# A change to a kernel

A Trainium2 kernel in Tile. Each change is traced through the code before it is run; then its result is given, and at the end why.

## The inputs

From the reference program:

~~~python
D_MODEL = 1024
BATCH = 1
SEQ = 128
DEPTH = 1
DEC_BATCH = 1
DEC_SEQ = 1024
PAST_LEN = 128
GRID_W = 64
MIX_WIDTH = D_MODEL
LRU_WIDTH = MIX_WIDTH // 2
LRU_BLOCKS = 8
LRU_BLOCK_W = LRU_WIDTH // LRU_BLOCKS
LRU_CONV_WIDTH = 4
LRU_CONV_PAD_LEFT = 2
LRU_C = 8.0
RET_WIDTH = MIX_WIDTH - LRU_WIDTH
RET_HEADS = 4
RET_HEAD_DIM = RET_WIDTH // RET_HEADS
RET_CHUNK = 128
IN_WIDTH = 2 * LRU_WIDTH + 4 * RET_WIDTH
FFN_HIDDEN = ((8 * D_MODEL // 3 + 127) // 128) * 128
FFN_CONV_WIDTH = 3
N_MOD = 6
EPS = 1e-6
kernel_name = 'hymba_rglru_retention_convffn_dit_step'
~~~

The reference program's inputs, by name, type and shape:

~~~text
x_prompt: float32 [1, 128, 1024]
x_sample: float32 [1, 1024, 1024]
state_lru_fw: float32 [1, 1, 512]
state_lru_bw: float32 [1, 1, 512]
state_ret_fw: float32 [1, 1, 4, 128, 128]
state_ret_bw: float32 [1, 1, 4, 128, 128]
c: float32 [1, 1024]
c_ctx: float32 [1024]
norm1_w: float32 [1, 1024]
w_mod: float32 [1, 1024, 6144]
b_mod: float32 [1, 6144]
w_in: float32 [1, 1024, 3072]
lru_conv_w: float32 [1, 4, 512]
lru_conv_b: float32 [1, 512]
lru_wa_fw: float32 [1, 8, 64, 64]
lru_ba_fw: float32 [1, 512]
lru_wx_fw: float32 [1, 8, 64, 64]
lru_bx_fw: float32 [1, 512]
lru_lambda_fw: float32 [1, 512]
lru_wa_bw: float32 [1, 8, 64, 64]
lru_ba_bw: float32 [1, 512]
lru_wx_bw: float32 [1, 8, 64, 64]
lru_bx_bw: float32 [1, 512]
lru_lambda_bw: float32 [1, 512]
ret_decay_fw: float32 [1, 4]
ret_decay_bw: float32 [1, 4]
ret_gn_w: float32 [1, 512]
w_out: float32 [1, 1024, 1024]
norm2_w: float32 [1, 1024]
ffn_w_gate: float32 [1, 1024, 2816]
ffn_w_up: float32 [1, 1024, 2816]
ffn_conv_w: float32 [1, 3, 3, 2816]
ffn_conv_b: float32 [1, 2816]
ffn_w_down: float32 [1, 2816, 1024]
final_norm_w: float32 [1024]
~~~

## The kernel

This version passes the check below. Parts that the changes do not touch are left out, as marked.

~~~python
import numpy as np
import concourse.bass as bass
import concourse.tile as tile
from concourse import mybir
F32 = mybir.dt.float32
F32R = mybir.dt.float32r
BF16 = mybir.dt.bfloat16
AF = mybir.ActivationFunctionType
ALU = mybir.AluOpType
MUL, ADD, SUB = ALU.mult, ALU.add, ALU.subtract
D = 1024
T = 1152
NB = 3
BW = 384
NT = 9
KD = 8
LW = 512
FH = 2816
NF = 22
EPS = 1e-6
U = T
P_N1, P_N2, P_CW, P_CB, P_GB, P_LAM, P_H0, P_GN = 0, 8, 16, 32, 36, 52, 385, 68
P_BM, P_FW, P_FB, P_NE, P_DL, P_C, P_BG = 72, 104, 302, 324, 352, 353, 369
NP = 393
AFTER = 'x2'
SEQ = 'm0 x4 x5 w0 m1 m2 w1 m3 x6 m4 w2 m5 m6 m7 x7 w3 x8 e x0 x1 x2'
RC, XS, BO = (1, 6), 9, (1, 2, 0)
WARM, NU, DSQ, M0 = 12, 14, 9, 8
XN, HLP, C0, CD, ET = ((0, 6), (1, 3)), (1, 1, 2), 6, 2, 5
PA, PB = (), (0, 2, 4, 6)
SHL = {(0, 4): (0,), (0, 5): (1,), (0, 6): (2,), (0, 7): (3,), (1, 0): (4,), (1, 1): (5,), (1, 2): (6,), (1, 3): (7,)}
TORD = (1, 2, 3, 0, 4, 5, 6, 7, 8)
DVE_SHIFT = (0, 1, 2, 3, 4, 5, 6, 7)
ORDER = ("L0 R0 L0 R0 R0 L0 R0 R0 L0 R0 L1 R1 R1 L1 R1 R1 L1 R1 R1 L1 "
         "R2 R2 L2 R2 R2 L2 R2 R2 L2 R3 R3 R3 R3 L3 R3 R3 L3 L2 L3 L3")
FIRST = (0, 12, 16, 8)
class Rot:
    def __init__(self, views):
        self.v, self.i = views, -1
    def __call__(self):
        self.i += 1
        return self.v[self.i % len(self.v)]
def body(tc, I, O):
    nc = tc.nc
    V, S, G, PE, Q = nc.vector, nc.scalar, nc.gpsimd, nc.tensor, nc.sync
    from contextlib import ExitStack
    ctx = ExitStack()
    with ctx:
        cp_ = ctx.enter_context(tc.tile_pool(name="cst", bufs=1))
        wp = ctx.enter_context(tc.tile_pool(name="wp", bufs=1))
        hp = ctx.enter_context(tc.tile_pool(name="hp", bufs=16))
        pp = ctx.enter_context(tc.tile_pool(name="pp", bufs=1, space=bass.MemoryType.PSUM))
        dp = ctx.enter_context(tc.tile_pool(name="dp", bufs=1, space=bass.MemoryType.DRAM))
        ps = pp.tile([128, 8, 512], F32, name="ps")
        ysc = dp.tile([NT, KD, 128, 128], F32, name="ysc")
        x2sc = dp.tile([NT, 128, D], F32, name="x2sc")
        rvec = dp.tile([2, 4, 128], F32, name="rvec")
        tvec = dp.tile([4, 256], F32, name="tvec")
        mrow = dp.tile([2, 2, D], F32, name="mrow")
        def new(n):
            uid[0] += 1
            return cp_.tile([128, n], F32, name="c%d" % uid[0])
        uid = [0]
        ident, par = new(128), new(NP)
        silu_c, Ac1, Bc1, Ac2, Bc2 = (new(16) for _ in range(5))
        rcol, ecol = new(28), new(28)
        negsp, halfsp = new(8), new(8)
        stat, mh = new(32), new(8)
        nlru, b1c, gcol, mc = new(8), new(16), new(16), new(56)
        def wr():
            return wp.tile([128, 1024], F32, name="wr", tag="wr", bufs=4)
        def wh():
            return wp.tile([128, 1024], F32R, name="wh", tag="wh", bufs=3)
        def wl():
            return wp.tile([128, 1024], F32R, name="wl", tag="wl", bufs=3)
        def wg():
            return wp.tile([128, 1024], F32, name="wg", tag="g", bufs=2)
        def wt():
            return wp.tile([128, 1024], F32, name="wt", tag="wt", bufs=2)
        def ht_(n=U, dt=F32R, name="h"):
            return hp.tile([128, n], dt, name=name, tag="h")
        pj = tc.tile_pool(name="pj", bufs=1)
        pq = pj.__enter__()
        def u_(name, n=U, dt=F32):
            return pq.tile([128, n], dt, name=name, tag="u", bufs=NU)
        def t_(name, n, bufs):
            return pq.tile([128, n], F32, name=name, tag=name, bufs=bufs)
        def pc(o, n=1):
            return par[:, o:o + n]
        hh = [ht_(U + 2, name="hh") for _ in range(KD)]
        hl = [ht_(U + 2, name="hl") for _ in range(KD)]
        def b3(v):
            return v.rearrange("p (b n) -> p b n", b=NB)
        def psg(b0):
            return ps[:, b0:b0 + NB, 0:BW]
        gb = Rot([0, 3])
        sbk = Rot([6, 7])
        def mm(out, l, r, start, stop):
            PE.matmul(out, l, r, start=start, stop=stop, skip_group_check=True)
        after = None
        def prep(src, n=1024, new=None):
            with tc.high_priority(offset=PREP):
                raw, h, l = (a()[:, :n] for a in new or (wr, wh, wl))
                with tc.issue_after(after) if after else ExitStack():
                    Q.dma_start(raw, src)
                S.activation(h, raw, AF.Copy)
                G.tensor_tensor(l, raw, h.bitcast(F32), SUB)
            return h, l
        def cols(b, shift):
            return slice(b * BW, (b + 1) * BW) if not shift else slice(0 if b == 0 else 2 + b * BW, 2 + (b + 1) * BW)
        def gemm_T(b0, w, xh, xl, shift=False):
            h, l = (a.rearrange("p (k m) -> p k m", m=128) for a in w)
            nk = len(xh)
            for k in range(nk):
                for i, (a, x) in enumerate(((h, xh), (h, xl), (l, xh))):
                    for b in range(NB):
                        o = slice(2 if shift and b else 0, BW + 2 if shift else BW)
                        mm(ps[:, b0 + b, o], a[:, k, :], x[k][:, cols(b, shift)],
                           k == 0 and i == 0, k == nk - 1 and i == 2)
        def row_load(c, new):
            row = new()[0:1, :]
            S.dma_start(row, I["crow"][:, c * D:(c + 1) * D])
            return row
        def silu_row(row, dst):
            S.activation(row, row, AF.Silu)
            G.partition_broadcast(dst, row)
            return dst
        xt, msc, msh = {}, {}, {}
        def x_load(t):
            n = len(xt)
            xt[t] = u_("xt", D) if 3 <= n < 6 or n == 8 else wg() if n % 6 < 2 else wr()
            return Q.dma_start(xt[t], I["x"][t * 128:(t + 1) * 128])
        def mod_load(k):
            msc[k] = u_("msc", D)
            return Q.dma_start(msc[k], I["wm"][0, k])
        def shift_load(k):
            msh[k] = wr()
            return S.dma_start(msh[k], I["wms"][k])
        crow = [wt() for c in range(2)]
        zero = t_("msk", BW, 1)
        V.memset(zero, 0.0)
        for _ in range(WARM):
            mm(ps[:, 0, :BW], zero[:, 0:128], zero, True, True)
        S.dma_start(par, I["par"])
        rows = [row_load(c, lambda: u_("row", D)) for c in (1, 0)]
        silu_row(rows[0], crow[1])
        S.dma_start(ident, I["ident"])
        x_load(3 * BO[0])
        V.memset(ecol, float(np.e))
        V.memset(mh, -0.5)
        S.activation(silu_c, pc(P_C, 16), AF.Silu)
        def x_norm(t):
            ss, rs = stat[:, t:t + 1], stat[:, 16 + t:17 + t]
            if t < DSQ:
                S.activation(mj(), xt[t], AF.Square, accum_out=ss)
            else:
                V.scalar_tensor_tensor(mj(), xt[t], 1.0, xt[t], MUL, MUL, accum_out=ss)
            V.tensor_scalar(ss, ss, 1.0 / D, EPS, MUL, ADD)
            G.tensor_tensor(rs, ss, mh[:, 0:1], ALU.pow)
            if t < XS:
                V.tensor_scalar(xt[t], xt[t], rs, None, MUL)
            else:
                S.activation(xt[t], xt[t], AF.Copy, scale=rs)
        def mj():
            return pq.tile([128, D], BF16, name="mj")
        def decays():
            sm = t_("am", BW, 1)
            lamdec = pc(P_LAM, 16)
            na, y, s, s2, p = (sm[:, 16 * i:16 * i + 16] for i in range(1, 6))
            V.tensor_scalar(na, lamdec, -1.0, None, MUL)
            V.tensor_tensor(na, na, lamdec, ALU.min)
            G.tensor_tensor(y, ecol[:, 0:16], na, ALU.pow)
            V.tensor_scalar(s, y, 2.0, None, ADD)
            V.reciprocal(s, s)
            V.tensor_tensor(s, s, y, MUL)
            V.tensor_tensor(s2, s, s, MUL)
            V.tensor_scalar(p, s2, 1.0 / 15.0, None, MUL)
            for n in (13, 11, 9, 7, 5, 3):
                V.scalar_tensor_tensor(p, p, 1.0 / n, s2, ADD, MUL)
            V.scalar_tensor_tensor(p, p, 1.0, s, ADD, MUL)
            V.tensor_scalar(na, lamdec, -1.0, 0.0, MUL, ALU.max)
            V.scalar_tensor_tensor(p, p, 2.0, na, MUL, ADD)
            V.tensor_scalar(negsp, p[:, 0:8], -8.0, None, MUL)
            V.tensor_scalar(halfsp, p[:, 0:8], 4.0, None, MUL)
            return p
        p = decays()
        def cond(v, k):
            return v.rearrange("p (c k) -> p c k", c=2)[:, :, k]
        def mod_dot(dst, k, raw, rows, junk, pin=False, cs=(1, 0), pool=()):
            for c in cs:
                if c in pool:
                    G.tensor_tensor(raw, raw, rows[c], MUL)
                    S.activation(raw, raw, AF.Copy, accum_out=dst[:, 8 * c + k:8 * c + k + 1])
                    continue
                i = V.scalar_tensor_tensor(junk if c == 1 else raw, raw, 1.0, rows[c], MUL, MUL,
                                           accum_out=dst[:, 8 * c + k:8 * c + k + 1])
                if pin and c == 1:
                    tc.keep_in_program_order(i)
        V.tensor_scalar(b1c[:, 0:8], pc(P_BM, 8), 1.0, None, ADD)
        V.tensor_scalar(b1c[:, 8:16], pc(P_BM + 24, 8), 1.0, None, ADD)
        tb4 = Rot([4, 5, 6, 7])
        def scale(k, c):
            mod_dot(Ac1, k, msc[k], crow, mj(), cs=(c,), pool=(0,) if k in PA else ())
            a = Ac1[:, 8 * c + k:8 * c + k + 1]
            V.tensor_scalar(a, a, b1c[:, k:k + 1], pc(P_N1 + k), ADD, MUL)
        def shift(k):
            if k in DVE_SHIFT:
                mod_dot(Bc1, k, msh[k], crow, mj(), pool=(0,) if k in PB else ())
                sh = cond(Bc1, k)
            else:
                b = tb4()
                for j in range(KD):
                    mm(ps[0:2, b, 0:128], silu_c[:, 2 * j:2 * j + 2], msh[k][:, j * 128:(j + 1) * 128], j == 0, j == 7)
                row = t_("sf", 128, 2)
                S.activation(row[0:2, :], ps[0:2, b, 0:128], AF.Copy)
                b = tb4()
                PE.transpose(ps[:, b, 0:2], row[0:2, :], ident[0:2, 0:2])
                sh = ps[:, b, 0:2]
            bm = pc(P_BM + 8 + k)
            S.activation(hh[k][:, 0:2], sh, AF.Identity, bias=bm)
            V.scalar_tensor_tensor(hl[k][:, 0:2], sh, bm, hh[k][:, 0:2].bitcast(F32), ADD, SUB)
        def front(k, i):
            blk = BO[i]
            if i == 0:
                scale(k, 1)
            bt = tb4()
            for j in range(3):
                PE.transpose(ps[:, bt, j * 128:(j + 1) * 128], xt[3 * blk + j][:, k * 128:(k + 1) * 128], ident)
            o = 2 + blk * BW
            for c, lo, hi in ((0, 0, 128), (1, 128, BW)) if blk == 0 else ((1, 0, BW),):
                sc = Ac1[:, 8 * c + k:8 * c + k + 1]
                h = hh[k][:, o + lo:o + hi]
                a = S.activation(h, ps[:, bt, lo:hi], AF.Copy, scale=sc)
                with tc.issue_after(a.ins):
                    for j in SHL.get((i, k), ()):
                        shift_load(j)
                if (k % 2 if HLP[i] == 2 else HLP[i]):
                    if c == 0 or blk:
                        th = t_("kb", BW, 2)
                    S.activation(th[:, lo:hi], ps[:, bt, lo:hi], AF.Copy, scale=sc)
                    G.tensor_tensor(hl[k][:, o + lo:o + hi], th[:, lo:hi], h.bitcast(F32), SUB)
                else:
                    V.scalar_tensor_tensor(hl[k][:, o + lo:o + hi], ps[:, bt, lo:hi], sc, h.bitcast(F32), MUL, SUB)
            if i == 0 and k == ET:
                for dst in [d for v in early.values() for d in v]:
                    V.tensor_copy(dst[:, 0:1], Ac1[:, 8 + k:9 + k])
            if i == 0 and 0 <= k - CD < C0:
                scale(k - CD, 0)
            if i == 1:
                if k >= C0:
                    scale(k, 0)
                shift(k)
        def m_const(i, kind, c, src):
            d = mc[:, 2 * i:2 * i + 2]
            S.activation(d, src, AF.Copy, scale=128.0 ** -0.5 if kind == "k" else 1.0)
            if kind != "x":
                return [d]
            e = mc[:, 48 + 2 * c:50 + 2 * c]
            V.tensor_scalar(e, d, pc(P_CW + 8 + c), pc(P_CB + c), MUL, ADD)
            return [e, d]
        def m_func(kind, c):
            f = {"l": AF.Gelu_apprx_tanh, "g": AF.Silu}.get(kind, AF.Identity)
            sc = 128.0 ** -0.5 if kind == "k" else 1.0
            return ((f, pc(P_CW + 8 + c)), (f, 1.0)) if kind == "x" else ((f, sc),)
        PREP = 0
        wf = []
        def wf_load(p):
            wf.append(prep(I["wfirst"][p], new=None if p < 3 else [lambda dt=dt: u_("wf", D, dt) for dt in (F32, F32R, F32R)]))
        def gemm_first(k, blk):
            h, l = (v.rearrange("p (k j m) -> p k j m", k=2, j=4)[:, k % 2] for v in wf[k // 2])
            sl = cols(blk, True)
            for j in range(4):
                for i, (w, x) in enumerate(((h, hh), (h, hl), (l, hh))):
                    mm(ps[:, j, 2 if blk else 0:BW + 2], w[:, j], x[k][:, sl], k == 0 and i == 0, k == KD - 1 and i == 2)
        early = {}
        for a in SEQ.split():
            if a == "e":
                for i, kind in zip(FIRST, "xkvq"):
                    early[i] = [u_(kind + "0") for _ in range(2 if kind == "x" else 1)]
                continue
            ld = {"w": wf_load, "m": mod_load, "s": shift_load, "x": x_load}[a[0]](int(a[1]))
            after = ld.ins if a == AFTER else after
        with tc.high_priority(offset=300):
            for j in range(3):
                x_norm(3 * BO[0] + j)
        front(0, 0)
        silu_row(rows[1], crow[0])
        evac = []
        for n, blk in enumerate(BO):
            for k in range(KD):
                if k < KD - 1:
                    front(k + 1, n)
                elif n < 2:
                    front(0, n + 1)
                gemm_first(k, blk)
                if (n, k) in XN:
                    for j in range(3):
                        x_norm(3 * BO[n + 1] + j)
                if (n, k) == RC:
                    ne = pc(P_NE, 28).rearrange("p (i h) -> p i h", h=4)
                    rc = rcol.rearrange("p (i h) -> p i h", h=4)
                    V.scalar_tensor_tensor(rc[:, 0:3], ne[:, 0:3], -1.0, p[:, None, 8:12].to_broadcast([128, 3, 4]), MUL, MUL)
                    V.scalar_tensor_tensor(rc[:, 3:7], ne[:, 3:7], -1.0, p[:, None, 12:16].to_broadcast([128, 4, 4]), MUL, MUL)
                    tc.keep_in_program_order(G.tensor_tensor(rcol, ecol, rcol, ALU.pow))
            for j, (i, kind) in enumerate(zip(FIRST, "xkvq")):
                cs = m_const(i, kind, 0, ps[:, j, 0:2]) if blk == 0 else None
                for e, (dst, (f, sc)) in enumerate(zip(early[i], m_func(kind, 0))):
                    if blk:
                        ev = S.activation(dst[:, blk * BW:(blk + 1) * BW], ps[:, j, 2:BW + 2], AF.Copy, scale=sc)
                    else:
                        S.activation(dst[:, 0:128], ps[:, j, 2:130], f, bias=cs[e][:, 0:1], scale=sc)
                        S.activation(dst[:, 128:BW], ps[:, j, 130:BW + 2], f, bias=cs[e][:, 1:2], scale=sc)
                        V.tensor_scalar(dst[:, BW:], dst[:, BW:], cs[e][:, 1:2], None, ADD)
            evac.append(ev.ins)
        vec = t_("sf", 128, 2)[:, 0:16]
        V.tensor_scalar(vec[:, 0:4], rcol[:, 4:8], pc(P_DL), None, ADD)
        V.tensor_copy(vec[:, 4:8], rcol[:, 12:16])
        V.tensor_copy(vec[:, 8:12], rcol[:, 0:4])
        V.tensor_copy(vec[:, 12:16], rcol[:, 16:20])
        b = sbk()
        PE.transpose(ps[0:16, b, 0:128], vec, ident)
        vrow = t_("so", 128, 1)
        V.tensor_copy(vrow[0:16, :], ps[0:16, b, 0:128])
        for i in range(2):
            Q.dma_start(tvec[:, i * 128:(i + 1) * 128], vrow[4 * i:4 * i + 4, :])
            Q.dma_start(rvec[i], vrow[8 + 4 * i:12 + 4 * i, :])
        def mtile(i, kind, c):
            if i in early:
                return early[i]
            dst = [u_(kind) for _ in range(2 if kind == "x" else 1)]
            w = prep(I["win"][i])
            g = gb()
            gemm_T(g, w, hh, hl, True)
            cs = m_const(i, kind, c, ps[:, g, 0:2])
            for e, (d, (f, sc)) in enumerate(zip(dst, m_func(kind, c))):
                S.activation(d[:, 0:128], ps[:, g, 2:130], f, bias=cs[e][:, 0:1], scale=sc)
                S.activation(d[:, 128:BW], ps[:, g, 130:BW + 2], f, bias=cs[e][:, 1:2], scale=sc)
                S.activation(b3(d)[:, 1:], ps[:, g + 1:g + NB, 2:BW + 2], f, bias=cs[e][:, 1:2], scale=sc)
            return dst
        def mod_bg(m, k, dst, rows, junk, raw, pin=False):
            with tc.issue_after(after) if after and m < 4 else ExitStack():
                Q.dma_start(raw, I["wm"][m, k])
            mod_dot(dst, k, raw, rows, junk, pin)
        def mod_gate(g, grow):
            for c in range(2):
                v = gcol[:, 8 * c:8 * c + 8]
                V.tensor_tensor(v, v, pc(P_BG + 8 * g, 8), ADD)
            b = sbk()
            PE.transpose(ps[0:16, b, 0:128], gcol, ident)
            S.activation(grow[0:16, 0:128], ps[0:16, b, 0:128], AF.Copy)
            Q.dma_start(mrow[g].rearrange("c (k n) -> (c k) n", n=128), grow[0:16, 0:128])
        todo = [(m, k) for m in (1, 2, 3) for k in range(KD)]
        def mod_step():
            if not todo:
                return
            m, k = todo.pop(0)
            with tc.high_priority(offset=PREP):
                mod_bg(m, k, (Bc2, Ac2, gcol)[m - 1], crow, mj(), wg(), True)
            if m == 1:
                V.tensor_scalar(cond(Bc2, k), cond(Bc2, k), pc(P_BM + 16 + k), None, ADD)
            elif m == 2:
                V.tensor_scalar(cond(Ac2, k), cond(Ac2, k), b1c[:, 8 + k:9 + k], pc(P_N2 + k), ADD, MUL)
        def lru(c):
# ... lines 364 to 374 left out
            gw = [a.rearrange("p (g m) -> p g m", m=128) for a in wgt]
            def gate(i, dst):
                g = gb()
                gemm_T(g, (gw[0][:, i, :], gw[1][:, i, :]), [xh], [xl])
                S.activation(b3(dst), psg(g), AF.Sigmoid, bias=pc(P_GB + 4 * i + c))
# ... lines 380 to 415 left out
        def ret(h):
            RK, = mtile(12 + h, "k", h)
            yield
            RV, = mtile(16 + h, "v", h)
            yield
            RVN, RSB, RSF = (u_(n) for n in ("rvn", "rsb", "rsf"))
# ... lines 422 to 430 left out
            SB, SF = (v[:, 0:1024].rearrange("p (c e) -> p c e", e=128) for v in (RSB, RSF))
# ... lines 432 to 471 left out
            RQ, = mtile(8 + h, "q", h)
            yield
            RG, = mtile(20 + h, "g", h)
            yield
            for blk in range(3):
# ... lines 477 to 513 left out
                Q.dma_start(ysc[3 * blk:3 * blk + 3, 2 * h + 1].rearrange("t p i -> p t i"),
                            RG[:, sl].rearrange("p (t i) -> p t i", i=128))
            yield
        gens = {"LR"[i] + str(c): f(c) for c in range(4) for i, f in enumerate((lru, ret))}
        for i, g in enumerate(ORDER.split()):
            PREP = 500 if i >= 10 else 100
            next(gens[g])
            if i >= M0:
                mod_step()
            if 4 not in early:
                early[4] = mtile(4, "l", 0)
        assert not todo
        Q.dma_start(O["nlru"], nlru)
        mod_gate(0, t_("so", 128, 1))
        g1 = [wg(), wg()]
        pj.__exit__(None, None, None)
        fp = ctx.enter_context(tc.tile_pool(name="fp", bufs=1))
        h2 = [fp.tile([128, KD, U], F32R, name="h2%d" % i) for i in range(2)]
# ... lines 532 to 534 left out
        Y = {}
        def y_load(t, part):
            if part == 0:
                Y[t] = (wh(), wl())
            y, (h, l) = wr(), Y[t]
            sl = slice(0, 768) if part == 0 else slice(768, 1024)
            ks = slice(0, 6) if part == 0 else slice(6, 8)
            Q.dma_start(y[:, sl].rearrange("p (k i) -> p k i", i=128), ysc[t, ks].rearrange("k p i -> p k i"))
            S.activation(h[:, sl], y[:, sl], AF.Copy)
            V.tensor_tensor(l[:, sl], y[:, sl], h[:, sl].bitcast(F32), SUB)
        def wo_prep(k):
            raw = wr()
            Q.dma_start(raw, I["wout"][k])
            S.activation(woh[k], raw, AF.Copy)
            G.tensor_tensor(wol[k], raw, woh[k].bitcast(F32), SUB)
        def nat(pair, xh, xl, w_h, w_l, first, last, hs=(0, 1)):
            for h in hs:
                for i, (a, w) in enumerate(((xh, w_h), (xh, w_l), (xl, w_h))):
                    mm(ps[:, pair + h, :], a, w[:, h * 512:(h + 1) * 512], first and i == 0, last and i == 2)
        def y_mm(t, k, pair):
            h, l = Y[t]
            sl = slice(k * 128, (k + 1) * 128)
            nat(pair, h[:, sl], l[:, sl], woh[k], wol[k], k == 0, k == KD - 1)
        def post(t, pair):
# ... lines 559 to 571 left out
            ht = fp.tile([128, KD, 128], F32, name="ht", tag="ht")
# ... lines 573 to 612 left out
        A = [(ht_(name="ah"), ht_(name="al")) for _ in range(2)]
# ... lines 614 to 635 left out
        def ffn_up(n):
            cva = cvs[n % 2]
            w = prep(I["wffn"][n, 1])
            g = 3
            gemm_T(g, w, h2h, h2l)
            with tc.high_priority(offset=150):
                V.tensor_tensor(b3(cva), b3(cva), psg(g), MUL)
            ah, al = A[n % 2] if n < NF - 1 else (h2h[0], h2l[0])
            S.activation(ah, cva, AF.Copy)
            V.tensor_tensor(al, cva, ah.bitcast(F32), SUB)
            return ah, al
        pf = Rot([6, 3, 0, 6, 3, 6, 0, 6, 0])
        AA = {}
        def down_mm(t, pair, n, w, first, last, hs=(0, 1)):
            ah, al = AA[n]
            sl = slice(t * 128, (t + 1) * 128)
            nat(pair, ah[:, sl], al[:, sl], w[0], w[1], first, last, hs)
        def hv(v):
            return v.rearrange("p (h n) -> p h n", h=2)
        def ffn_down(n):
            w = prep(I["wdown"][n])
            for t in range(NT):
                pair = pf()
                down_mm(t, pair, n, w, True, True)
                if n == 0:
                    V.tensor_copy(hv(acc[t]), ps[:, pair:pair + 2, :])
                else:
                    with tc.high_priority(offset=150):
                        V.tensor_tensor(hv(acc[t]), hv(acc[t]), ps[:, pair:pair + 2, :], ADD)
# ... lines 665 to 670 left out
        for n in range(2, NF):
# ... lines 672 to 676 left out
            if n == 2:
                crow2 = [silu_row(row_load(c, wr), wt()) for c in range(2)]
            if 3 <= n < 11:
                mod_bg(4, n - 3, gcol, crow2, fp.tile([128, D], BF16, name="mj2", tag="ht"), wr())
            if n == 11:
                mod_gate(1, wt())
                g2 = [wg(), wg()]
                for c in range(2):
                    Q.dma_start(g2[c], mrow[1, c:c + 1].to_broadcast([128, D]))
        fnw = wt()
        Q.dma_start(fnw, I["fnw"].to_broadcast([128, D]))
        def last_prep(n, h, l, fold):
            raw = wr()
            Q.dma_start(raw, I["wdown"][n])
            if fold:
                V.tensor_tensor(raw, raw, g2[1], MUL)
            S.activation(h, raw, AF.Copy)
            (G if fold else V).tensor_tensor(l, raw, h.bitcast(F32), SUB)
            return h, l
        def x2_add(t):
            x2 = wr()
            Q.dma_start(x2, x2sc[t])
            G.tensor_tensor(acc[t], acc[t], g2[0 if t == 0 else 1], MUL)
            G.tensor_tensor(acc[t], acc[t], x2, ADD)
# ... lines 701 to 730 left out
        tiles = TORD
# ... lines 732 to 738 left out
_OUTS = {"yp": (128, D), "ys": (1024, D), "nlru": (128, 8), "nret_fw": (4, 128, 128), "nret_bw": (4, 128, 128)}
def _pack(inputs):
    f = {k: np.asarray(v, dtype=np.asarray(v).dtype) for k, v in inputs.items()}
    col = lambda a, n: np.asarray(a).reshape(n, 128).T
    d = {}
    d["x"] = np.concatenate([f["x_prompt"][0], f["x_sample"][0]], 0)
    par = np.zeros((128, NP), np.float32)
    def put(o, a):
        par[:, o:o + a.shape[1]] = a
    put(P_N1, col(f["norm1_w"][0], 8))
    put(P_N2, col(f["norm2_w"][0], 8))
    put(P_CW, col(f["lru_conv_w"][0], 16))
    put(P_CB, col(f["lru_conv_b"][0], 4))
    for i, n in enumerate(("lru_ba_fw", "lru_bx_fw", "lru_ba_bw", "lru_bx_bw")):
        put(P_GB + 4 * i, col(f[n][0], 4))
    for i, s in enumerate(("fw", "bw")):
# ... lines 755 to 758 left out
    bm = f["b_mod"][0].reshape(6, D)
# ... lines 760 to 764 left out
    ne = np.stack([p + 1, 127 - p, 0 * p + 128, p + 1, 128 - p, p, 0 * p + 128], 1)
    put(P_NE, np.repeat(ne, 4, axis=1))
    par[127, P_DL] = 1.0
    for i, m in enumerate((2, 5)):
        put(P_BG + 8 * i, col(bm[m], 8))
    put(P_C, np.stack([col(f["c_ctx"], 8), col(f["c"][0], 8)], 2).reshape(128, 16))
    d["par"] = par
    d["ident"] = np.eye(128, dtype=np.float32)
    wm = f["w_mod"][0].reshape(D, 6, 8, 128).transpose(1, 2, 3, 0)
    d["wm"] = wm[[1, 3, 4, 2, 5]]
    d["wms"] = f["w_mod"][0].reshape(8, 128, 6, 8, 128)[:, :, 0].transpose(2, 1, 0, 3).reshape(8, 128, 1024)
    d["wms"] = np.stack([wm[0][k] if k in DVE_SHIFT else d["wms"][k] for k in range(8)])
    d["crow"] = np.concatenate([f["c_ctx"], f["c"][0]]).reshape(1, 2 * D)
    d["win"] = f["w_in"][0].reshape(8, 128, 24, 128).transpose(2, 1, 0, 3).reshape(24, 128, 1024)
    d["wfirst"] = d["win"][list(FIRST)].reshape(4, 128, 4, 2, 128).transpose(2, 1, 3, 0, 4).reshape(4, 128, 1024)
    wg = np.zeros((4, 128, 4, 128), np.float32)
    for i, n in enumerate(("lru_wa_fw", "lru_wx_fw", "lru_wa_bw", "lru_wx_bw")):
        for b in range(8):
            s = 64 * (b % 2)
# ... lines 784 to 793 left out
def kernel(**inputs):
# ... lines 795 to 798 left out
    I = {n: nc.dram_tensor("in_" + n, a.shape, mybir.dt.from_np(a.dtype), kind="ExternalInput").ap()
         for n, a in arrays.items()}
    O = {n: nc.dram_tensor("out_" + n, s, F32, kind="ExternalOutput").ap() for n, s in _OUTS.items()}
# ... lines 802 to 809 left out
~~~

## The check

Each version is built for the chip and then run in the instruction-level simulator with its race detector on. The run must end, and the outputs must be finite and agree with the reference within bounds. A version can fail by a data race, a semaphore race, a deadlock, NaN or inf, wrong values, a read of memory that it has not written, or a refusal by the build. The simulator fills memory that was never written with NaN and refuses most reads of bytes that still belong to an earlier tile. Tile gives a tile its slot at its first write; tiles of one tag take their slots in the order in which the code first writes them, while other ready work may be reordered; a deadlock over slots is found when the kernel is built. The race detector takes semaphore waits and drains, with what follows from them, as order. Queue order serves between TensorE's matmuls and transposes, except in the row-tile case below; on another engine it does not order a compute instruction's write after an earlier compute instruction's read, whatever the distance. It also counts as data races, when nothing orders them, two engines on one PSUM bank and 32-partition quadrant, reads included; two matmuls from different row tiles of one tiling mode into one bank and quadrant; and two Pool instructions in which different Q7 cores both read or both write the same 16 partitions, the cores being counted from each operand's start partition. A wait on an engine's compute instruction covers its earlier compute instructions. Most reads of SBUF or PSUM bytes last written under another tensor's name are refused, padding included.

## Change 1, to the kernel above

~~~diff
--- before.py
+++ after.py
@@ -22,17 +22,14 @@
 P_N1, P_N2, P_CW, P_CB, P_GB, P_LAM, P_H0, P_GN = 0, 8, 16, 32, 36, 52, 385, 68
 P_BM, P_FW, P_FB, P_NE, P_DL, P_C, P_BG = 72, 104, 302, 324, 352, 353, 369
 NP = 393
-AFTER = 'x2'
-SEQ = 'm0 x4 x5 w0 m1 m2 w1 m3 x6 m4 w2 m5 m6 m7 x7 w3 x8 e x0 x1 x2'
-RC, XS, BO = (1, 6), 9, (1, 2, 0)
-WARM, NU, DSQ, M0 = 12, 14, 9, 8
-XN, HLP, C0, CD, ET = ((0, 6), (1, 3)), (1, 1, 2), 6, 2, 5
+SEQ = 'c1 m0 p0 w0 x0 m1 x1 c0 m2 x2 w1 m3 x3 p1 m4 x4 w2 m5 x5 m6 x6 w3 m7 x7 | l0 s0 l1 s1 y0 s2 y1 s3 y2 s4 y3 s5 y4 s6 y5 s7 y6 y7'
+WARM, NU, CD, DK, M0 = 8, 14, 1, 4, 8
+EXTRA = ((4, 'l', 0), (20, 'g', 0))
+CB = (6, 2)
 PA, PB = (), (0, 2, 4, 6)
-SHL = {(0, 4): (0,), (0, 5): (1,), (0, 6): (2,), (0, 7): (3,), (1, 0): (4,), (1, 1): (5,), (1, 2): (6,), (1, 3): (7,)}
 TORD = (1, 2, 3, 0, 4, 5, 6, 7, 8)
-DVE_SHIFT = (0, 1, 2, 3, 4, 5, 6, 7)
-ORDER = ("L0 R0 L0 R0 R0 L0 R0 R0 L0 R0 L1 R1 R1 L1 R1 R1 L1 R1 R1 L1 "
-         "R2 R2 L2 R2 R2 L2 R2 R2 L2 R3 R3 R3 R3 L3 R3 R3 L3 L2 L3 L3")
+ORDER = ("L0 R0 L0 R0 R0 L0 R0 R0 L0 R0 L1 R1 R1 L1 R1 R1 R1 L1 R1 L1 "
+         "L2 R2 R2 L2 R2 R2 L2 R2 R3 R2 R3 R3 R3 L3 R3 R3 L2 L3 L3 L3")
 FIRST = (0, 12, 16, 8)
 class Rot:
     def __init__(self, views):
@@ -62,7 +59,7 @@
             return cp_.tile([128, n], F32, name="c%d" % uid[0])
         uid = [0]
         ident, par = new(128), new(NP)
-        silu_c, Ac1, Bc1, Ac2, Bc2 = (new(16) for _ in range(5))
+        Ac1, Bc1, Ac2, Bc2 = (new(16) for _ in range(4))
         rcol, ecol = new(28), new(28)
         negsp, halfsp = new(8), new(8)
         stat, mh = new(32), new(8)
@@ -97,12 +94,12 @@
         sbk = Rot([6, 7])
         def mm(out, l, r, start, stop):
             PE.matmul(out, l, r, start=start, stop=stop, skip_group_check=True)
-        after = None
+        after, last_load = None, [None]
         def prep(src, n=1024, new=None):
             with tc.high_priority(offset=PREP):
                 raw, h, l = (a()[:, :n] for a in new or (wr, wh, wl))
                 with tc.issue_after(after) if after else ExitStack():
-                    Q.dma_start(raw, src)
+                    last_load[0] = Q.dma_start(raw, src)
                 S.activation(h, raw, AF.Copy)
                 G.tensor_tensor(l, raw, h.bitcast(F32), SUB)
             return h, l
@@ -117,57 +114,68 @@
                         o = slice(2 if shift and b else 0, BW + 2 if shift else BW)
                         mm(ps[:, b0 + b, o], a[:, k, :], x[k][:, cols(b, shift)],
                            k == 0 and i == 0, k == nk - 1 and i == 2)
-        def row_load(c, new):
-            row = new()[0:1, :]
-            S.dma_start(row, I["crow"][:, c * D:(c + 1) * D])
-            return row
-        def silu_row(row, dst):
-            S.activation(row, row, AF.Silu)
-            G.partition_broadcast(dst, row)
-            return dst
-        xt, msc, msh = {}, {}, {}
-        def x_load(t):
-            n = len(xt)
-            xt[t] = u_("xt", D) if 3 <= n < 6 or n == 8 else wg() if n % 6 < 2 else wr()
-            return Q.dma_start(xt[t], I["x"][t * 128:(t + 1) * 128])
+        def mj():
+            return pq.tile([128, D], BF16, name="mj")
+        def order():
+            return tc.issue_after(after) if after else ExitStack()
+        def crow_load(c):
+            row = crow[c][0:1, :]
+            with order():
+                ld = Q.dma_start(row, I["crow"][:, c * D:(c + 1) * D])
+            b = CB[c]
+            for h in range(2):
+                mm(ps[:, b + h, :], ones[0:1, :], row[:, h * 512:(h + 1) * 512], True, True)
+            S.activation(crow[c].rearrange("p (h n) -> p h n", h=2), ps[:, b:b + 2, :], AF.Silu)
+            return ld
+        xs, xb, msc, msh = {}, {}, {}, {}
+        def x_load(k):
+            xs[k] = u_("xs")[:, BW:]
+            with order():
+                return Q.dma_start(xs[k], I["xt"][k, :, BW:])
+        def y_load(k):
+            xb[k] = t_(*YT[k])
+            with order():
+                return Q.dma_start(xb[k], I["xt"][k, :, :BW])
         def mod_load(k):
-            msc[k] = u_("msc", D)
-            return Q.dma_start(msc[k], I["wm"][0, k])
+            msc[k] = wg() if k % 2 else wr()
+            with order():
+                return Q.dma_start(msc[k], I["wm"][0, k])
         def shift_load(k):
             msh[k] = wr()
-            return S.dma_start(msh[k], I["wms"][k])
+            with order():
+                return Q.dma_start(msh[k], I["wms"][k])
+        def par_load(i):
+            with order():
+                return Q.dma_start(ident, I["ident"]) if i else Q.dma_start(par, I["par"])
+        YT = [(n, BW, c) for n, c in (("kb", 2), ("qf", 1), ("qb", 1), ("am", 1), ("kb", 2), ("qf", 1), ("qb", 1), ("am", 1))]
         crow = [wt() for c in range(2)]
+        ones = t_("so", 128, 1)
+        V.memset(ones, 1.0)
         zero = t_("msk", BW, 1)
         V.memset(zero, 0.0)
         for _ in range(WARM):
             mm(ps[:, 0, :BW], zero[:, 0:128], zero, True, True)
-        S.dma_start(par, I["par"])
-        rows = [row_load(c, lambda: u_("row", D)) for c in (1, 0)]
-        silu_row(rows[0], crow[1])
-        S.dma_start(ident, I["ident"])
-        x_load(3 * BO[0])
         V.memset(ecol, float(np.e))
         V.memset(mh, -0.5)
-        S.activation(silu_c, pc(P_C, 16), AF.Silu)
-        def x_norm(t):
-            ss, rs = stat[:, t:t + 1], stat[:, 16 + t:17 + t]
-            if t < DSQ:
-                S.activation(mj(), xt[t], AF.Square, accum_out=ss)
-            else:
-                V.scalar_tensor_tensor(mj(), xt[t], 1.0, xt[t], MUL, MUL, accum_out=ss)
-            V.tensor_scalar(ss, ss, 1.0 / D, EPS, MUL, ADD)
-            G.tensor_tensor(rs, ss, mh[:, 0:1], ALU.pow)
-            if t < XS:
-                V.tensor_scalar(xt[t], xt[t], rs, None, MUL)
-            else:
-                S.activation(xt[t], xt[t], AF.Copy, scale=rs)
-        def mj():
-            return pq.tile([128, D], BF16, name="mj")
+        PREP = 0
+        wf = []
+        def wf_load(p):
+            wf.append(prep(I["wfirst"][p], new=None if p < 3 else (wr, lambda: u_("wf", D, F32R), lambda: u_("wf", D, F32R))))
+        def wl_load(i):
+            wf.append(prep(I["win"][EXTRA[i][0]], new=(wr, lambda: u_("wf", D, F32R), lambda: u_("wf", D, F32R))))
+        def loads(seq):
+            nonlocal after
+            for a in seq.split():
+                ld = {"w": wf_load, "m": mod_load, "s": shift_load, "x": x_load, "y": y_load, "c": crow_load,
+                      "p": par_load, "l": wl_load}[a[0]](int(a[1])) or last_load[0]
+                after = ld.ins
+        seq = SEQ.split("|")
+        loads(seq[0])
         def decays():
-            sm = t_("am", BW, 1)
+            sm = t_("sf", 128, 2)
             lamdec = pc(P_LAM, 16)
             na, y, s, s2, p = (sm[:, 16 * i:16 * i + 16] for i in range(1, 6))
-            V.tensor_scalar(na, lamdec, -1.0, None, MUL)
+            tc.keep_in_program_order(V.tensor_scalar(na, lamdec, -1.0, None, MUL))
             V.tensor_tensor(na, na, lamdec, ALU.min)
             G.tensor_tensor(y, ecol[:, 0:16], na, ALU.pow)
             V.tensor_scalar(s, y, 2.0, None, ADD)
@@ -182,8 +190,11 @@
             V.scalar_tensor_tensor(p, p, 2.0, na, MUL, ADD)
             V.tensor_scalar(negsp, p[:, 0:8], -8.0, None, MUL)
             V.tensor_scalar(halfsp, p[:, 0:8], 4.0, None, MUL)
-            return p
-        p = decays()
+            ne = pc(P_NE, 28).rearrange("p (i h) -> p i h", h=4)
+            rc = rcol.rearrange("p (i h) -> p i h", h=4)
+            V.scalar_tensor_tensor(rc[:, 0:3], ne[:, 0:3], -1.0, p[:, None, 8:12].to_broadcast([128, 3, 4]), MUL, MUL)
+            V.scalar_tensor_tensor(rc[:, 3:7], ne[:, 3:7], -1.0, p[:, None, 12:16].to_broadcast([128, 4, 4]), MUL, MUL)
+            tc.keep_in_program_order(G.tensor_tensor(rcol, ecol, rcol, ALU.pow))
         def cond(v, k):
             return v.rearrange("p (c k) -> p c k", c=2)[:, :, k]
         def mod_dot(dst, k, raw, rows, junk, pin=False, cs=(1, 0), pool=()):
@@ -198,58 +209,41 @@
                     tc.keep_in_program_order(i)
         V.tensor_scalar(b1c[:, 0:8], pc(P_BM, 8), 1.0, None, ADD)
         V.tensor_scalar(b1c[:, 8:16], pc(P_BM + 24, 8), 1.0, None, ADD)
-        tb4 = Rot([4, 5, 6, 7])
+        SS = u_("ss")
         def scale(k, c):
             mod_dot(Ac1, k, msc[k], crow, mj(), cs=(c,), pool=(0,) if k in PA else ())
             a = Ac1[:, 8 * c + k:8 * c + k + 1]
             V.tensor_scalar(a, a, b1c[:, k:k + 1], pc(P_N1 + k), ADD, MUL)
         def shift(k):
-            if k in DVE_SHIFT:
-                mod_dot(Bc1, k, msh[k], crow, mj(), pool=(0,) if k in PB else ())
-                sh = cond(Bc1, k)
-            else:
-                b = tb4()
-                for j in range(KD):
-                    mm(ps[0:2, b, 0:128], silu_c[:, 2 * j:2 * j + 2], msh[k][:, j * 128:(j + 1) * 128], j == 0, j == 7)
-                row = t_("sf", 128, 2)
-                S.activation(row[0:2, :], ps[0:2, b, 0:128], AF.Copy)
-                b = tb4()
-                PE.transpose(ps[:, b, 0:2], row[0:2, :], ident[0:2, 0:2])
-                sh = ps[:, b, 0:2]
-            bm = pc(P_BM + 8 + k)
+            mod_dot(Bc1, k, msh[k], crow, mj(), pool=(0,) if k in PB else ())
+            sh, bm = cond(Bc1, k), pc(P_BM + 8 + k)
             S.activation(hh[k][:, 0:2], sh, AF.Identity, bias=bm)
             V.scalar_tensor_tensor(hl[k][:, 0:2], sh, bm, hh[k][:, 0:2].bitcast(F32), ADD, SUB)
-        def front(k, i):
-            blk = BO[i]
-            if i == 0:
-                scale(k, 1)
-            bt = tb4()
-            for j in range(3):
-                PE.transpose(ps[:, bt, j * 128:(j + 1) * 128], xt[3 * blk + j][:, k * 128:(k + 1) * 128], ident)
-            o = 2 + blk * BW
-            for c, lo, hi in ((0, 0, 128), (1, 128, BW)) if blk == 0 else ((1, 0, BW),):
-                sc = Ac1[:, 8 * c + k:8 * c + k + 1]
-                h = hh[k][:, o + lo:o + hi]
-                a = S.activation(h, ps[:, bt, lo:hi], AF.Copy, scale=sc)
-                with tc.issue_after(a.ins):
-                    for j in SHL.get((i, k), ()):
-                        shift_load(j)
-                if (k % 2 if HLP[i] == 2 else HLP[i]):
-                    if c == 0 or blk:
-                        th = t_("kb", BW, 2)
-                    S.activation(th[:, lo:hi], ps[:, bt, lo:hi], AF.Copy, scale=sc)
-                    G.tensor_tensor(hl[k][:, o + lo:o + hi], th[:, lo:hi], h.bitcast(F32), SUB)
-                else:
-                    V.scalar_tensor_tensor(hl[k][:, o + lo:o + hi], ps[:, bt, lo:hi], sc, h.bitcast(F32), MUL, SUB)
-            if i == 0 and k == ET:
-                for dst in [d for v in early.values() for d in v]:
-                    V.tensor_copy(dst[:, 0:1], Ac1[:, 8 + k:9 + k])
-            if i == 0 and 0 <= k - CD < C0:
-                scale(k - CD, 0)
-            if i == 1:
-                if k >= C0:
-                    scale(k, 0)
-                shift(k)
+        def modulate(k, c, src, lo, hi):
+            sc = Ac1[:, 8 * c + k:8 * c + k + 1]
+            h = hh[k][:, 2 + lo:2 + hi]
+            S.activation(h, src, AF.Copy, scale=sc)
+            V.scalar_tensor_tensor(hl[k][:, 2 + lo:2 + hi], src, sc, h.bitcast(F32), MUL, SUB)
+        def square(k, src, sl):
+            if k == 0:
+                S.activation(SS[:, sl], src, AF.Square)
+            else:
+                S.activation(src, src, AF.Square)
+                G.tensor_tensor(SS[:, sl], SS[:, sl], src, ADD)
+        def norm(blks, b):
+            n = len(blks)
+            t0, nt = 3 * blks[0], 3 * n
+            for i in range(nt):
+                mm(ps[:, b, i:i + 1], SS[:, (t0 + i) * 128:(t0 + i + 1) * 128], ones[:, 0:1], True, True)
+            ss, rs = stat[:, t0:t0 + nt], stat[:, 16 + t0:16 + t0 + nt]
+            V.tensor_scalar(ss, ps[:, b, 0:nt], 1.0 / D, EPS, MUL, ADD)
+            G.tensor_tensor(rs, ss, mh[:, 0:1].to_broadcast([128, nt]), ALU.pow)
+            r = SS[:, t0 * 128:(t0 + nt) * 128]
+            V.tensor_tensor(r.rearrange("p (t i) -> p t i", i=128), ident[:, None, :].to_broadcast([128, nt, 128]),
+                            rs[:, :, None].to_broadcast([128, nt, 128]), MUL)
+            for i, blk in enumerate(blks):
+                mm(ps[:, b + i, 0:BW], ones, SS[:, blk * BW:(blk + 1) * BW], True, True)
+            S.activation(r.rearrange("p (b n) -> p b n", b=n), ps[:, b:b + n, 0:BW], AF.Copy)
         def m_const(i, kind, c, src):
             d = mc[:, 2 * i:2 * i + 2]
             S.activation(d, src, AF.Copy, scale=128.0 ** -0.5 if kind == "k" else 1.0)
@@ -262,56 +256,72 @@
             f = {"l": AF.Gelu_apprx_tanh, "g": AF.Silu}.get(kind, AF.Identity)
             sc = 128.0 ** -0.5 if kind == "k" else 1.0
             return ((f, pc(P_CW + 8 + c)), (f, 1.0)) if kind == "x" else ((f, sc),)
-        PREP = 0
-        wf = []
-        def wf_load(p):
-            wf.append(prep(I["wfirst"][p], new=None if p < 3 else [lambda dt=dt: u_("wf", D, dt) for dt in (F32, F32R, F32R)]))
-        def gemm_first(k, blk):
-            h, l = (v.rearrange("p (k j m) -> p k j m", k=2, j=4)[:, k % 2] for v in wf[k // 2])
-            sl = cols(blk, True)
-            for j in range(4):
-                for i, (w, x) in enumerate(((h, hh), (h, hl), (l, hh))):
-                    mm(ps[:, j, 2 if blk else 0:BW + 2], w[:, j], x[k][:, sl], k == 0 and i == 0, k == KD - 1 and i == 2)
-        early = {}
-        for a in SEQ.split():
-            if a == "e":
-                for i, kind in zip(FIRST, "xkvq"):
-                    early[i] = [u_(kind + "0") for _ in range(2 if kind == "x" else 1)]
-                continue
-            ld = {"w": wf_load, "m": mod_load, "s": shift_load, "x": x_load}[a[0]](int(a[1]))
-            after = ld.ins if a == AFTER else after
+        def m_finish(kind, c, dst, cs):
+            for e, (d, (f, sc)) in enumerate(zip(dst, m_func(kind, c))):
+                S.activation(d[:, 0:128], dst[-1][:, 0:128], f, bias=cs[e][:, 0:1], scale=sc)
+                S.activation(d[:, 128:], dst[-1][:, 128:], f, bias=cs[e][:, 1:2], scale=sc)
+        def w_first(j, k):
+            if j >= 4:
+                return [v[:, k * 128:(k + 1) * 128] for v in wf[j]]
+            return [v.rearrange("p (k j m) -> p k j m", k=2, j=4)[:, k % 2, j] for v in wf[k // 2]]
+        def part(k, js, blks, bank, by_tile):
+            prod = [(j, i, w, x) for j in js for i, (w, x) in enumerate(zip((0, 0, 1), (hh, hl, hh)))]
+            for j, i, w, x in prod if by_tile else sorted(prod, key=lambda q: q[1]):
+                for blk in blks:
+                    mm(ps[:, bank(j, blk), 2 if blk else 0:BW + 2], w_first(j, k)[w], x[k][:, cols(blk, True)],
+                       k == 0 and i == 0, k == KD - 1 and i == 2)
+        def sample(k):
+            scale(k, 1)
+            modulate(k, 1, xs[k], BW, T)
+        def block0(k):
+            modulate(k, 0, xb[k][:, 0:128], 0, 128)
+            modulate(k, 1, xb[k][:, 128:], 128, BW)
+            shift(k)
+        early, raws = {}, []
         with tc.high_priority(offset=300):
-            for j in range(3):
-                x_norm(3 * BO[0] + j)
-        front(0, 0)
-        silu_row(rows[1], crow[0])
-        evac = []
-        for n, blk in enumerate(BO):
+            sample(0)
+        for k in range(KD):
+            if k < KD - 1:
+                sample(k + 1)
+            part(k, range(4), (1, 2), lambda j, blk: 2 * j + blk - 1, k == KD - 1)
+            square(k, xs[k], slice(BW, T))
+            if k >= CD:
+                scale(k - CD, 0)
+            if k + 1 < len(seq):
+                loads(seq[k + 1])
+        for j, kind in enumerate("xkvq"):
+            early[FIRST[j]] = dst = [u_(kind + "0") for _ in range(2 if kind == "x" else 1)]
+            S.activation(dst[-1][:, BW:].rearrange("p (b n) -> p b n", b=2), ps[:, 2 * j:2 * j + 2, 2:BW + 2], AF.Copy)
+        norm((1, 2), 0)
+        for n, (i, kind, c) in enumerate(EXTRA):
             for k in range(KD):
-                if k < KD - 1:
-                    front(k + 1, n)
-                elif n < 2:
-                    front(0, n + 1)
-                gemm_first(k, blk)
-                if (n, k) in XN:
-                    for j in range(3):
-                        x_norm(3 * BO[n + 1] + j)
-                if (n, k) == RC:
-                    ne = pc(P_NE, 28).rearrange("p (i h) -> p i h", h=4)
-                    rc = rcol.rearrange("p (i h) -> p i h", h=4)
-                    V.scalar_tensor_tensor(rc[:, 0:3], ne[:, 0:3], -1.0, p[:, None, 8:12].to_broadcast([128, 3, 4]), MUL, MUL)
-                    V.scalar_tensor_tensor(rc[:, 3:7], ne[:, 3:7], -1.0, p[:, None, 12:16].to_broadcast([128, 4, 4]), MUL, MUL)
-                    tc.keep_in_program_order(G.tensor_tensor(rcol, ecol, rcol, ALU.pow))
-            for j, (i, kind) in enumerate(zip(FIRST, "xkvq")):
-                cs = m_const(i, kind, 0, ps[:, j, 0:2]) if blk == 0 else None
-                for e, (dst, (f, sc)) in enumerate(zip(early[i], m_func(kind, 0))):
-                    if blk:
-                        ev = S.activation(dst[:, blk * BW:(blk + 1) * BW], ps[:, j, 2:BW + 2], AF.Copy, scale=sc)
-                    else:
-                        S.activation(dst[:, 0:128], ps[:, j, 2:130], f, bias=cs[e][:, 0:1], scale=sc)
-                        S.activation(dst[:, 128:BW], ps[:, j, 130:BW + 2], f, bias=cs[e][:, 1:2], scale=sc)
-                        V.tensor_scalar(dst[:, BW:], dst[:, BW:], cs[e][:, 1:2], None, ADD)
-            evac.append(ev.ins)
+                part(k, (4 + n,), (1, 2), lambda j, blk: 2 * n + blk + 1, False)
+                if n == 0 and k < CD:
+                    scale(KD - CD + k, 0)
+            if n == 0:
+                for j in range(4):
+                    d = early[FIRST[j]][-1][:, BW:]
+                    V.tensor_tensor(d, d, SS[:, BW:], MUL)
+            early[i] = [u_("e")]
+            V.tensor_tensor(early[i][0][:, BW:].rearrange("p (b n) -> p b n", b=2), ps[:, 2 * n + 2:2 * n + 4, 2:BW + 2],
+                            SS[:, BW:].rearrange("p (b n) -> p b n", b=2), MUL)
+        c_bank = lambda j, blk: (6, 7, 0, 1, 2, 3)[j]
+        FK = tuple(zip(FIRST, "xkvq", (0,) * 4)) + EXTRA
+        for k in range(KD):
+            block0(k)
+            square(k, xb[k], slice(0, BW))
+            if k == DK:
+                decays()
+            if k == KD - 1:
+                norm((0,), 4)
+            part(k, range(len(FK)), (0,), c_bank, k == KD - 1)
+        for j, (i, kind, c) in enumerate(FK):
+            dst = early[i]
+            b = c_bank(j, 0)
+            cs = m_const(i, kind, c, ps[:, b, 0:2])
+            V.tensor_tensor(dst[-1][:, :BW], ps[:, b, 2:BW + 2], SS[:, :BW], MUL)
+            m_finish(kind, c, dst, cs)
+        gb()
         vec = t_("sf", 128, 2)[:, 0:16]
         V.tensor_scalar(vec[:, 0:4], rcol[:, 4:8], pc(P_DL), None, ADD)
         V.tensor_copy(vec[:, 4:8], rcol[:, 12:16])
@@ -332,10 +342,8 @@
             g = gb()
             gemm_T(g, w, hh, hl, True)
             cs = m_const(i, kind, c, ps[:, g, 0:2])
-            for e, (d, (f, sc)) in enumerate(zip(dst, m_func(kind, c))):
-                S.activation(d[:, 0:128], ps[:, g, 2:130], f, bias=cs[e][:, 0:1], scale=sc)
-                S.activation(d[:, 128:BW], ps[:, g, 130:BW + 2], f, bias=cs[e][:, 1:2], scale=sc)
-                S.activation(b3(d)[:, 1:], ps[:, g + 1:g + NB, 2:BW + 2], f, bias=cs[e][:, 1:2], scale=sc)
+            V.tensor_tensor(b3(dst[-1]), ps[:, g:g + NB, 2:BW + 2], b3(SS), MUL)
+            m_finish(kind, c, dst, cs)
             return dst
         def mod_bg(m, k, dst, rows, junk, raw, pin=False):
             with tc.issue_after(after) if after and m < 4 else ExitStack():
@@ -520,8 +528,6 @@
             next(gens[g])
             if i >= M0:
                 mod_step()
-            if 4 not in early:
-                early[4] = mtile(4, "l", 0)
         assert not todo
         Q.dma_start(O["nlru"], nlru)
         mod_gate(0, t_("so", 128, 1))
@@ -675,9 +681,11 @@
                 ffn_down(n - 1)
             AA[n] = ffn_up(n)
             if n == 2:
-                crow2 = [silu_row(row_load(c, wr), wt()) for c in range(2)]
+                crow = [wt() for c in range(2)]
+                for c in range(2):
+                    crow_load(c)
             if 3 <= n < 11:
-                mod_bg(4, n - 3, gcol, crow2, fp.tile([128, D], BF16, name="mj2", tag="ht"), wr())
+                mod_bg(4, n - 3, gcol, crow, fp.tile([128, D], BF16, name="mj2", tag="ht"), wr())
             if n == 11:
                 mod_gate(1, wt())
                 g2 = [wg(), wg()]
@@ -742,6 +750,7 @@
     col = lambda a, n: np.asarray(a).reshape(n, 128).T
     d = {}
     d["x"] = np.concatenate([f["x_prompt"][0], f["x_sample"][0]], 0)
+    d["xt"] = d["x"].T.reshape(8, 128, T)
     par = np.zeros((128, NP), np.float32)
     def put(o, a):
         par[:, o:o + a.shape[1]] = a
@@ -772,8 +781,7 @@
     d["ident"] = np.eye(128, dtype=np.float32)
     wm = f["w_mod"][0].reshape(D, 6, 8, 128).transpose(1, 2, 3, 0)
     d["wm"] = wm[[1, 3, 4, 2, 5]]
-    d["wms"] = f["w_mod"][0].reshape(8, 128, 6, 8, 128)[:, :, 0].transpose(2, 1, 0, 3).reshape(8, 128, 1024)
-    d["wms"] = np.stack([wm[0][k] if k in DVE_SHIFT else d["wms"][k] for k in range(8)])
+    d["wms"] = wm[0]
     d["crow"] = np.concatenate([f["c_ctx"], f["c"][0]]).reshape(1, 2 * D)
     d["win"] = f["w_in"][0].reshape(8, 128, 24, 128).transpose(2, 1, 0, 3).reshape(24, 128, 1024)
     d["wfirst"] = d["win"][list(FIRST)].reshape(4, 128, 4, 2, 128).transpose(2, 1, 3, 0, 4).reshape(4, 128, 1024)
~~~

### Trace

1. The diff, in order.
- Constants: `AFTER`, `BO`, `SHL` and others go. `SEQ` gains a `|`, and `EXTRA`, `CB`, `DK` arrive. `ORDER` is rearranged.
- `silu_c` goes. `last_load` is added to `prep`.
- `row_load`/`silu_row` become `crow_load`: a K=1 matmul with `ones` into banks `CB[c]`, `CB[c]+1`, then Silu into the tile of tag `wt`.
- `x_load`, `y_load`: transposed x into tags `u`, `kb`, `qf`, `qb`, `am`.
- `ones = t_("so", 128, 1)`: a new tile of tag `so`, one slot, in pool `pj`.
- `decays` moves to tag `sf` and takes in the `rcol` lines.
- `SS` of tag `u`; `modulate`, `square`, `norm`, `part`, `block0` replace `front`, `x_norm`, `gemm_first`.
- `mtile` multiplies by `SS`. The late `early[4]` block goes.
- FFN `n == 2`: `crow = [wt()...]`, then `crow_load(c)`.
- `_pack`: `xt` added, `wms` simplified.

2. `crow_load` at the front. `V.memset(ones, 1.0)` precedes `loads(seq[0])`, so `ones[0:1, :]` is written. The row is [1,1024], two matmuls of 512 columns, each one bank. c=1 uses banks 2 and 3, c=0 banks 6 and 7. The Silu reads two adjacent banks and writes the whole of `crow[c]`, after the matmuls have read row 0. This closes on the tile dependencies.

3. Name capture. There are two functions named `y_load` in `body`. `loads` looks the name up when called, and both calls (`loads(seq[0])`, and `loads(seq[k + 1])` at k=0 only, since `len(seq)` is 2) precede the second `def y_load(t, part)`. They meet the first. `crow` is rebound later, and `crow_load` then writes the new tiles, as intended.

4. Slots of tag `u`, 14. First writes: xs 0 to 7 and the two `wf` tiles of w3 make 10, `SS` 11, l0 13, l1 15. The fifteenth takes the slot of `xs[0]`, whose last access is `square(0, ...)` at k=0. Does that wait on l1? Its inputs are x0 alone and `modulate(0)` needs c1, m0 and p0, all earlier in the list. The evacuations and the two `e` tiles take six more; the unwritten half of `x0` comes at `m_finish`. Squares of k=1..7 free enough. This closes.

5. Tags of `xb`. `kb` has two slots, for y0 and y4; y5 needs the `qf` slot of y1. `xb[1]` is last read in `square(1, ...)` after `block0(1)`, which needs s1 and y1, both before y5 in the load chain, and `part(1)` needs l0 and l1, earlier still. y6 and y7 wait likewise on k=2 and k=3; s2 and s3 precede them. `am` is free for y3, and `decays` now uses `sf`, where 16*6+16 = 112 of 128 columns are used. No cycle here.

6. PSUM banks. Sample pass: `2*j + blk - 1` for j=0..3 gives banks 0 to 7. First extra: banks 2, 3; second: 4, 5; `norm((1,2), 0)`: 0, 1. Block 0: 6, 7, 0, 1, 2, 3 and `norm((0,), 4)` in bank 4. Within a bank each group is alone; the start matmul writes the same columns that follow. For blk 0 the width is 386, for others 384, all under 512. The Trainium skill's one-bank rule is kept. VectorE instructions here take at most one PSUM input.

7. `norm`. `ss` comes from N=1 matmuls of SS against `ones[:, 0:1]`; GpSimd's pow reads `ss`, `mh` in SBUF only. The diagonal is put in SS after the sums are read, then `ones` times it broadcasts r, and the Copy writes it back. Shapes for two blocks: nt=6, 768 columns. This closes, and it also shows `ones` live through block 0.

8. Columns 0 and 1 of `hh` (the shift) are written by `shift(k)` inside `block0(k)`, before `part(k, ..., (0,))` reads them. Sample parts use `cols(blk, True)`, which starts at 2+BW for blk 1. No unwritten read.

9. Who else uses the one slot of tag `so`? The unchanged line `vrow = t_("so", 128, 1)` follows the block 0 pass and is first written by `V.tensor_copy(vrow[0:16, :], ps[0:16, b, 0:128])`. Later there is `mod_gate(0, t_("so", 128, 1))`. With `bufs=1`, `vrow` gets the slot only when `ones` is released, and a release depends on every accessor of `ones`. Is the last accessor before `vrow`? If it were `norm((0,), 4)`, the slot would pass on.

10. It is not. At FFN `n == 2` the new loop calls `crow_load(c)`, whose line is `mm(ps[:, b + h, :], ones[0:1, :], row[...], True, True)`. `ones` is the same tile; no printed line rebinds it, and the diff adds none. So the release of `ones` waits for matmuls in the FFN, long after `vrow`, after `mod_gate(0, ...)` and after `pj.__exit__`.

11. Does that matmul wait on `vrow` in turn? For c=0 it writes banks 6 and 7. `b = sbk()` for `vec` gives bank 6 on its first call after the printed definitions, and `vrow`'s copy reads `ps[0:16, 6, 0:128]`. The later matmul overwrites that bank of the same tile `ps`, so it must follow the copy. The copy waits for the slot, the slot for the matmul, the matmul for the copy: a closed cycle.

12. A second route, not needing the bank: `vrow` feeds `tvec` and `rvec` through DMA, and `mod_gate(0, ...)` takes another `so` tile behind `vrow`. Pool `fp` is opened after `pj` leaves; its tiles `h2` may sit on the bytes of `pj`, and those too are held while `ones` is live. Whether a builder would instead object to a tile of a closed pool is not shown, but the slot rule alone blocks `vrow`.

13. Remaining places. `SS` stays in tag `u` until the last `mtile`, leaving 13 slots for `lru` and `ret` under the new `ORDER`; their tile calls are partly left out, so this sum cannot be formed. It could only add another slot cycle. The `_pack` change matches: `xt` is [8,128,1152], and `wm[0]` is [8,128,1024].

14. Weighing. The front closes wherever it can be followed. The tile `ones`, in a one-slot tag reused by `vrow`, is read again in the FFN, so the wait cannot be met on any schedule. The forecast is a deadlock over slots found by the build; a refusal or foreign-bytes read over the closed pool is a lesser possibility.

Verdict before the run: it deadlocks (chance of passing: 6 in 100).

### Result

The version deadlocked.

~~~text
DeadlockException: Deadlock detected!
Tile wg_1336 (needed by I-1337, InstDMACopy from kernel.py::350) is waiting for a slot of tag 'g' of pool 'wp' (bufs=2); all of that tag's slots are held by wg_1109, wg_1227.
Tile so_934 (needed by I-935, InstTensorCopy from kernel.py::333) is waiting for a slot of tag 'so' (without tag= or offset=, a tile's tag is its name) of pool 'pj' (bufs=1); all of that tag's slots are held by so_112.
Tile wh_1747 (needed by I-1750, InstActivation from kernel.py::103) is waiting for a slot of tag 'wh' (without tag= or offset=, a tile's tag is its name) of pool 'wp' (bufs=3); all of that tag's slots are held by wh_1233, wh_1432, wh_1658.
Tile wr_2184 (needed by I-2187, InstDMACopy from kernel.py::102) is waiting for a slot of tag 'wr' (without tag= or offset=, a tile's tag is its name) of pool 'wp' (bufs=4); all of that tag's slots are held by wr_1746, wr_1984, wr_2074, wr_2082.
If the tiles on a line above must be live at the same time, raise bufs= for their tag or give some of them another tag.
  line 810, in kernel: with tile.TileContext(nc, schedule_with_timeline_sim=True) as tc:
~~~

## Trying a fix

Steps 9 to 11 found it: the message's so_112 is `ones`, and so_934 is `vrow`, refused the one slot of tag 'so'. The FFN call of `crow_load` needs its own ones tile; one from `wr()` adds no space, unlike a constant tile.

~~~diff
--- before.py
+++ after.py
@@ -682,4 +682,6 @@
             AA[n] = ffn_up(n)
             if n == 2:
+                ones = wr()[:, 0:128]
+                V.memset(ones, 1.0)
                 crow = [wt() for c in range(2)]
                 for c in range(2):
~~~

The first `ones` now ends with `norm((0,), 4)`, so `vrow` gets its slot and no access outlives `pj`. `crow_load` sees the rebound name. Tag `wr` takes one tile where the old kernel took two row tiles, and no space is added. The waits on 'g', 'wh' and 'wr' probably follow from the stuck copy. The main risk is a hidden fault in the `u` slots, where `SS` leaves 13 for partly left-out code. Chance of passing: 72 in 100.

The patched version passed the check.

The run confirms that a separate ones tile for the FFN frees the slot of `so`, and that no other fault hid behind it, the feared `u` shortage included; the patched version was not run on a chip. It cures the fault for the check, and the change stays whole. It costs one more `V.memset` and a `wr` slot held until the matmuls of the two FFN `crow_load` calls have read it. The printed lines show no other place to mend.

## Why change 1 failed

A slot is freed only after all accessors of its tile, and a tile of a one-slot tag waits for that release; both come from the stated slot rule and `bufs=1`. Before the change the cycle of step 11 could not close: in the printed lines the tag's tiles were `vrow` and the one given to `mod_gate(0, ...)`, each finished with before the next, and the rows were spread by `G.partition_broadcast`, which reads no such tile.

On a chip. The build stops while the instructions are being ordered, so no program exists and nothing reaches a chip.

The trace in hindsight. Steps 9 to 11 decided it, and they hold.

Step 5 is false in "16*6+16 = 112 of 128 columns are used": `range(1, 6)` ends at 5, so the last slice of `sm` ends at column 96. It fits in 128 all the same, so the step's conclusion stands.

Step 13 could not form the sum for tag `u`; the patched version keeps that tag as it was and passed, so the slots suffice.

To carry over. When a helper used at the start of a kernel is called again much later, list every tile it reads and check that the tiles of the same tag first written in between can do without the slot which that tile holds. In a tag of one slot they cannot, and the build deadlocks when the later call has to wait for one of them.
